# A change to a kernel

A Trainium2 kernel in Tile. Each change is traced through the code before it is run; then its result is given, and at the end why.

## The inputs

From the reference program:

~~~python
D_MODEL = 1024
BATCH = 1
SEQ = 512
DEPTH = 2
CHUNK = 64
N_META = 16
SB_HEADS = 8
SB_HEAD_DIM = 64
SB_WIDTH = SB_HEADS * SB_HEAD_DIM
CONV_CH = D_MODEL // 2
CONV_K = 31
D_FF = 2816
Q_BLOCK = 128
NORM_EPS = 1e-6
LN_EPS = 1e-5
IN_SIZES = [SB_WIDTH, SB_WIDTH, SB_WIDTH, CONV_CH, CONV_CH, D_MODEL, D_MODEL]
IN_SPLITS = [int(s) for s in np.cumsum(IN_SIZES)[:-1]]
IN_WIDTH = int(sum(IN_SIZES))
kernel_name = "hybrid_stickbreak_conformer_macaron"
_drawn_inputs = setup_inputs
def setup_inputs(seed: int = 0) -> dict:
    key = jax.random.key(seed)
    ks = iter(jax.random.split(key, 32))
    def w(shape, fan_in, scale=1.0):
        return jax.random.normal(next(ks), shape, jnp.float32) * (scale * fan_in ** -0.5)
    def gain(shape):
        return 1.0 + 0.05 * jax.random.normal(next(ks), shape, jnp.float32)
    def bias(shape):
        return 0.02 * jax.random.normal(next(ks), shape, jnp.float32)
    L_ = DEPTH
    return {
        "x": jax.random.normal(next(ks), (BATCH, SEQ, D_MODEL), jnp.float32),
        "meta": jax.random.normal(next(ks), (N_META, D_MODEL), jnp.float32),
        "ffn1_norm": gain((L_, D_MODEL)),
        "ffn1_w_gate": w((L_, D_MODEL, D_FF), D_MODEL),
        "ffn1_w_up": w((L_, D_MODEL, D_FF), D_MODEL),
        "ffn1_w_down": w((L_, D_FF, D_MODEL), D_FF),
        "mix_norm": gain((L_, D_MODEL)),
        "w_in": w((L_, D_MODEL, IN_WIDTH), D_MODEL),
        "w_attn_out": w((L_, SB_WIDTH, D_MODEL), SB_WIDTH),
        "conv_w": w((L_, CONV_K, CONV_CH), CONV_K),
        "conv_b": bias((L_, CONV_CH)),
        "conv_ln_g": gain((L_, CONV_CH)),
        "conv_ln_b": bias((L_, CONV_CH)),
        "w_conv_out": w((L_, CONV_CH, D_MODEL), CONV_CH),
        "w_out": w((L_, D_MODEL, D_MODEL), D_MODEL),
        "ffn2_norm": gain((L_, D_MODEL)),
        "ffn2_w_gate": w((L_, D_MODEL, D_FF), D_MODEL),
        "ffn2_w_up": w((L_, D_MODEL, D_FF), D_MODEL),
        "ffn2_w_down": w((L_, D_FF, D_MODEL), D_FF),
        "final_norm": gain((D_MODEL,)),
    }
def setup_inputs(seed=0):
    import zlib
    import numpy as np
    out = dict(_drawn_inputs(seed))
    spreads = {}
    factors = {'conv_b': 3.641, 'conv_ln_b': 6.856}
    for name, (base, spread) in spreads.items():
        noise = np.random.default_rng([zlib.crc32(name.encode()), seed]).standard_normal(out[name].shape)
        drawn = base * np.exp(spread * noise) if base else spread * noise
        out[name] = __import__('jax').numpy.asarray(drawn.astype(out[name].dtype))
    for name, factor in factors.items():
        out[name] = (out[name] * factor).astype(out[name].dtype)
    return out
~~~

## The kernel

This version passes the check below. Parts that the changes do not touch are left out, as marked.

~~~python
from contextlib import ExitStack, contextmanager
import concourse.bass as bass
import concourse.tile as tile
from concourse import mybir
from concourse._compat import with_exitstack
F32 = mybir.dt.float32
F32R = mybir.dt.float32r
BF16 = mybir.dt.bfloat16
AF = mybir.ActivationFunctionType
ALU = mybir.AluOpType
P = 128
D = 1024
SEQ = 512
META = 16
T = SEQ + META
HALF = T // 2
KD = D // P
DEPTH = 2
DFF = 2816
KF = DFF // P
GROUPS = ((0, 4), (4, 10), (10, 16), (16, 22))
PLAIN = 2
ORDER = (0, 4, 1, 5, 2, 6, 3, 7)
CONV = 512
TAPS = 31
PAD = TAPS - 1
LATE = 1000000
EARLY = 3000
CONV_STEP = 4
GS_FILL = ((0,), (1,), (2,3), (4,5, 6, 7))
NEG = -1e30
N_NORM = 3 * DEPTH * KD + KD
C_CONVB = N_NORM
C_LNG = C_CONVB + DEPTH * 4
C_LNB = C_LNG + DEPTH * 4
C_CONVW = C_LNB + DEPTH * 4
N_PAR = C_CONVW + DEPTH * 4 * TAPS
C_ID = 0
C_TRI = 128
C_MASK = 256
C_L4 = 496
C_MS = 752
N_CONST = 784
@with_exitstack
def kernel_body(ctx, tc, hT, par, const, wg1, wu1, wd1, win, wao, wco, wout, wg2, wu2, wd2, out):
    nc = tc.nc
    act, dve, pool, pe = nc.scalar, nc.vector, nc.gpsimd, nc.tensor
    cst = ctx.enter_context(tc.tile_pool(name="cst", bufs=1))
    hpool = ctx.enter_context(tc.tile_pool(name="hpool", bufs=1))
    upool = ctx.enter_context(tc.tile_pool(name="upool", bufs=1))
    wpool = ctx.enter_context(tc.tile_pool(name="wpool", bufs=1))
    npool = ctx.enter_context(tc.tile_pool(name="npool", bufs=1))
    spool = ctx.enter_context(tc.tile_pool(name="spool", bufs=1))
    def f(ap):
        return ap.bitcast(F32)
    def split(x, hi, lo):
        act.copy(hi, x)
        dve.tensor_tensor(out=lo, in0=x, in1=f(hi), op=ALU.subtract)
    @contextmanager
    def priority(offset):
        old = tc.cur_priority
        tc.cur_priority = max(0, old + offset)
        yield
        tc.cur_priority = old
    NOSYNC = mybir.DependencyInfo(mybir.DependencyClass.NoSync, mybir.DependencyReason.DATA)
    SETS = {AF.Ln: "natural_log_exp_and_others", AF.Exp: "natural_log_exp_and_others",
            AF.Silu: "silu_and_others", AF.Sigmoid: "sigmoid_and_others"}
    table = {"set": None, "load": None, "acts": []}
    def fn(out, in_, func, **kw):
        need = SETS[func]
        if table["set"] != need:
            load = act.preload_act_table_set(need)
            for p in table["acts"]:
                tc.add_manual_dep(load.ins, p.ins.name, NOSYNC, reason="table order")
            table.update(set=need, load=load, acts=[])
        i = act.activation(out, in_, func, **kw)
        tc.add_manual_dep(i.ins, table["load"].ins.name, NOSYNC, reason="table order")
        table["acts"].append(i)
    QUAD = ("w11", "s1", "s2", "w21", "s3", "w22", "s4")
    RAW_OF = {"w11": (0, 0), "w22": (1, 1), "w12": (0, 1), "w21": (1, 0)}
    DONE = {"w11": ("w11",), "s1": (), "s2": (), "w21": (), "s3": ("s3",), "w22": ("w22",), "s4": ("s1", "w21")}
    FULL, XO = "full", "x"
    def pv(ps, mode):
        return ps[:, :, :HALF] if mode == FULL else ps[:, 0, :SEQ]
    def sv(t, mode):
        return t[:, :T].rearrange("p (a b) -> p a b", a=2) if mode == FULL else t[:, META:T]
    def ranges(mode):
        return ((0, 0, HALF), (1, HALF, HALF)) if mode == FULL else ((0, META, SEQ),)
    def tri(t, mode):
        return t[:, :T] if mode == FULL else t[:, META:T]
    units = []
    for l in range(DEPTH):
        for fi, (wg, wu, wd) in enumerate(((wg1, wu1, wd1), (wg2, wu2, wd2))):
            if fi == 1:
                for i in range(4):
                    units += [(("b", l, i), win[l, 16 + i], 8), (("a", l, i), win[l, 12 + i], 8)]
                for i in range(4):
                    units += [(("q", l, i), win[l, i], 8), (("k", l, i), win[l, 4 + i], 8), (("v", l, i), win[l, 8 + i], 8)]
                    if i:
                        units += [(("gs", l, j), win[l, 20 + j], 8) for j in GS_FILL[i - 1]]
                units += [(("gs", l, j), win[l, 20 + j], 8) for j in GS_FILL[3]]
                units += [(("ao", l, jj), wao[l, jj], 8) for jj in range(4)]
                units += [(("gc", l, j), win[l, 28 + j], 8) for j in range(8)]
                units += [(("co", l, jj), wco[l, jj], 8) for jj in range(4)]
                units += [(("wo", l, j), wout[l, j], 8) for j in ORDER]
            for m in range(PLAIN):
                units += [((f"g{fi}", l, m), wg[l, m], 8), ((f"u{fi}", l, m), wu[l, m], 8)]
            m = PLAIN
            for gi, (m0, m1) in enumerate(GROUPS):
                while m < m1:
                    units += [((n, fi, l, m), (wg[l], wu[l], m), n) for n in QUAD]
                    m += 2
                units += [((f"d{fi}", l, gi, j), wd[l, j, :, m0:m1], m1 - m0) for j in ORDER]
    LOOK = 3
    RAW = 3
    state = {"prep": 0, "use": 0, "fetch": 0, "out": 0, "sums": 0, "raw": 1}
    ready, raws = {}, {}
    quads = {"pool": None, "of": None}
    def pieces(n, block=None):
        key, src, nk = units[n]
        if nk in QUAD:
            wg, wu, m = src
            k, c = RAW_OF[block or nk]
            return [(4 * e, 4 * e + 4, w[m + c, :, 4 * k:4 * k + 4]) for e, w in enumerate((wg, wu))]
        return [(a, b, src[:, a:b]) for a, b in (((0, 2), (2, nk)) if n == 0 else ((0, nk),))]
    fetches = []
    for n, (key, src, nk) in enumerate(units):
        if nk == "w11":
            fetches += [n, n + 5, n + 3]
        elif nk not in QUAD:
            fetches.append(n)
    def fetch():
        while state["fetch"] < len(fetches) and state["out"] < state["raw"]:
            n = fetches[state["fetch"]]
            state["fetch"] += 1
            state["out"] += 1
            raw = wpool.tile([P, 8, P], F32, tag="wr", bufs=RAW, name="wr")
            for a, b, src in pieces(n):
                nc.sync.dma_start(raw[:, a:b], src)
            raws[units[n][0]] = raw
    def fetch_sums():
        n = state["sums"]
        while n < len(units) and units[n][2] != "w11":
            n += 1
        if n == len(units) or units[n][0][1:3] != quads["of"]:
            return
        state["sums"] = n + 1
        _, *at = units[n][0]
        for name, first in (("s1", "w11"), ("s3", "w22")):
            t = quads["pool"].tile([P, 8, P], F32, tag=name, bufs=2, name=name)
            for a, b, src in pieces(n, first):
                nc.sync.dma_start(t[:, a:b], src)
            for a, b, src in pieces(n, "w12"):
                pool.dma_start(t[:, a:b], src, accum_op=ALU.add)
            raws[(name, *at)] = t
    def prep_unit():
        n = state["prep"]
        key, src, nk = units[n]
        state["prep"] += 1
        fetch()
        hi = wpool.tile([P, 8, P], F32R, tag="wh", bufs=4, name="wh")
        lo = wpool.tile([P, 8, P], F32R, tag="wl", bufs=4, name="wl")
        ready[key] = (hi, lo)
        if nk not in QUAD:
            raw = raws.pop(key)
            for a, b in ((0, 2), (2, nk)) if n == 0 else ((0, nk),):
                split(raw[:, a:b], hi[:, a:b], lo[:, a:b])
            state["out"] -= 1
        else:
            at = key[1:]
            if nk == "w11":
                fetch_sums()
            if nk in ("s2", "s4"):
                x, y = raws[("s1", *at)], raws[("w22" if nk == "s2" else "w21", *at)]
                dve.tensor_tensor(out=x, in0=x, in1=y, op=ALU.add)
            split(raws[("s1" if nk in ("s2", "s4") else nk, *at)], hi, lo)
            for d in DONE[nk]:
                del raws[(d, *at)]
                state["out"] -= d in RAW_OF
        if state["raw"] > 1:
            fetch()
    def unit(*key):
        while state["prep"] < min(len(units), state["use"] + 1 + LOOK):
            if units[state["prep"]][2] in QUAD and quads["pool"] is None:
                break
            prep_unit()
        assert units[state["use"]][0] == key, (units[state["use"]][0], key)
        state["use"] += 1
        return ready.pop(key)
    def gemm(ps, w, k0, nk, xs, mode, a=0, b=None):
        hi, lo = w
        for k in range(a, nk if b is None else b):
            xh, xl = xs[k]
            for pi, (wt, xt) in enumerate(((hi, xh), (hi, xl), (lo, xh))):
                for c, s, n in ranges(mode):
                    pe.matmul(ps[:, c, :n], wt[:, k0 + k, :], xt[:, s:s + n],
                              start=(k == 0 and pi == 0), stop=(k == nk - 1 and pi == 2))
    prm = cst.tile([P, N_PAR], F32, name="prm")
    nc.sync.dma_start(prm, par)
    h = [hpool.tile([P, T], F32, name=f"h{k}") for k in range(KD)]
    for n, k in enumerate(ORDER):
        nc.sync.dma_start(h[k], hT[:, k])
        if n in (0, 3):
            prep_unit()
    state["raw"] = RAW
    neg = cst.tile([P, N_NORM], F32, name="neg")
    dve.tensor_scalar(out=neg, in0=prm[:, :N_NORM], scalar1=-1.0, scalar2=None, op0=ALU.mult)
    cc = cst.tile([P, N_CONST], F32, name="cc")
    nc.sync.dma_start(cc, const)
    ident = cc[:, C_ID:C_ID + P]
    ones = cst.tile([P, P], F32, name="ones")
    pool.memset(ones, 1.0)
    onesm = cst.tile([P, P], F32R, name="onesm")
    dve.tensor_scalar(out=onesm, in0=ones, scalar1=-1.0, scalar2=None, op0=ALU.mult)
    trir = cst.tile([P, P], F32R, name="trir")
    dve.tensor_copy(trir, cc[:, C_TRI:C_TRI + P])
    identb = cst.tile([P, P], BF16, name="identb")
    dve.tensor_copy(identb, ident)
    maskb = cst.tile([P, 240], BF16, name="maskb")
    dve.tensor_copy(maskb, cc[:, C_MASK:C_MASK + 240])
    masksb = cst.tile([64, 32], BF16, name="masksb")
    dve.tensor_copy(masksb, cc[:64, C_MS:C_MS + 32])
    l4 = cc[:64, C_L4:C_L4 + 2 * P]
    bias = cst.tile([P, 4], F32, name="bias")
# ... lines 225 to 228 left out
    B_ONE, B_ZERO = bias[:, 2:3], bias[:, 3:4]
    def col(c):
        return prm[:, c:c + 1]
    def prepare(tp, k, ncol, st, mode=FULL, alloc=None):
        hk = tri(h[k], mode)
        uh = upool.tile([P, T], F32R, tag=f"uh{k}", bufs=1, name=f"uh{k}")
        ul = upool.tile([P, T], F32R, tag=f"ul{k}", bufs=1, name=f"ul{k}")
        act.activation(tri(uh, mode), hk, AF.Copy, scale=col(ncol + k))
        dve.scalar_tensor_tensor(out=tri(ul, mode), in0=hk, scalar=col(ncol + k), in1=f(tri(uh, mode)),
                                 op0=ALU.mult, op1=ALU.subtract)
        st.setdefault("u", {})[k] = (uh, ul)
        squares(tp, k, st, mode)
        st["ncol"] = ncol
        if alloc is not None and 0 <= k - 4 < 3:
            sums(alloc, k - 4, st, mode)
    def squares(tp, k, st, mode):
        hk = tri(h[k], mode)
        sq = tp.tile([P, T], F32, tag="nt", bufs=3, name="sq")
        act.activation(tri(sq, mode), hk, AF.Square)
        n = st["n"] = st.get("n", -1) + 1
        if n == 0:
            st["sq0"] = sq
        else:
            if n == 1:
                st["sum"] = npool.tile([P, T], F32, tag="nsum", bufs=1, name="nsum")
            a = st["sq0"] if n == 1 else st["sum"]
            eng = dve if n >= KD - 2 else pool
            eng.tensor_tensor(out=tri(st["sum"], mode), in0=tri(a, mode), in1=tri(sq, mode), op=ALU.add)
    def halves(mode):
        TH = (T if mode == FULL else SEQ) // 2
        return slice(T - 2 * TH, T - TH), slice(T - TH, T)
    def two(t, mode):
        TH = (T if mode == FULL else SEQ) // 2
        return t[:, :2 * TH].rearrange("p (a b) -> p a b", a=2)
    def stile(kk, name):
        sp, tag, bufs = ((spool, "sa", 8), (spool, "sa", 8), (spool, "sb", 4), (quads["pool"], "sc", 4))[kk]
        return sp.tile([P, T], F32R, tag=tag, bufs=bufs, name=name)
    def sums(alloc, kk, st, mode):
        a, b, ncol = kk, kk + 4, st["ncol"]
        t1, t2 = halves(mode)
        ga, gb, na = col(ncol + a), col(ncol + b), neg[:, ncol + a:ncol + a + 1]
        t, r1, r2 = (two(alloc(), mode) for _ in range(3))
        act.activation(t[:, 1], h[b][:, t2], AF.Copy, scale=gb)
        act.activation(t[:, 0], h[a][:, t2], AF.Copy, scale=ga)
        for o, x, g, y, op in ((r1[:, 0], h[a][:, t2], ga, t[:, 1], ALU.subtract),
                               (r1[:, 1], h[a][:, t1], na, r1[:, 0], ALU.add),
                               (r2[:, 0], h[a][:, t1], ga, t[:, 0], ALU.subtract),
                               (r2[:, 1], h[b][:, t1], gb, r1[:, 1], ALU.add)):
            dve.scalar_tensor_tensor(out=o, in0=x, scalar=g, in1=y, op0=ALU.mult, op1=op)
        parts = []
        for r in (r1, r2):
            hi, lo = (two(stile(kk, n), mode) for n in ("sh", "sl"))
            split(r, hi, lo)
            parts.append((hi, lo))
        st.setdefault("S", {})[kk] = parts
    def rstd_from(tp, src, ps, n, eps, epscol, mode, dst):
        for b, s, w in ranges(mode):
            pe.matmul(ps[:, b, :w], ones, src[:, s:s + w], start=True, stop=True)
        x, y = (tp.tile([P, T], F32, tag="nt", bufs=3, name="nt") for _ in range(2))
        rsqrt(sv(dst, mode), sv(x, mode), sv(y, mode), pv(ps, mode), n, eps, epscol)
    def rsqrt(r, x, y, ps, n, eps, epscol):
        fn(r, ps, AF.Ln, bias=bias[:, epscol:epscol + 1], scale=1.0 / n)
        fn(r, r, AF.Exp, bias=B_ZERO, scale=-0.5)
        dve.tensor_scalar(out=x, in0=ps, scalar1=1.0 / n, scalar2=eps, op0=ALU.mult, op1=ALU.add)
        dve.tensor_tensor(out=y, in0=r, in1=r, op=ALU.mult)
        dve.scalar_tensor_tensor(out=y, in0=y, scalar=-0.5, in1=x, op0=ALU.mult, op1=ALU.mult)
        dve.scalar_tensor_tensor(out=r, in0=y, scalar=1.5, in1=r, op0=ALU.add, op1=ALU.mult)
    def rms_rstd(tp, st, ps, mode):
        dst = npool.tile([P, T], F32, tag="rstd", bufs=1, name="rstd")
        rstd_from(tp, st["sum"], ps, D, 1e-6, 0, mode, dst)
        return dst
    def finish(fp, ptile, w, nk, xs):
        W = SEQ // 2
        st, mode, k = fin, XO, KD - 1
        pn = ptile("pb")
        sq = fp.tile([P, SEQ], F32, tag="nt", bufs=3, name="sq")
        rs = []
        for b in range(2):
            c = slice(META + b * W, META + b * W + W)
            o = slice(b * W, b * W + W)
            pd = ptile()
            hi, lo = w
            for kk in range(nk):
                xh, xl = xs[kk]
                for pi, (wt, xt) in enumerate(((hi, xh), (hi, xl), (lo, xh))):
                    pe.matmul(pd[:, 0, :W], wt[:, kk, :], xt[:, c], start=(kk == 0 and pi == 0),
                              stop=(kk == nk - 1 and pi == 2))
            if b == 0:
                for e in range(2):
                    pe.matmul(pn[:, e, :W], ones, st["sum"][:, META + e * W:META + e * W + W], start=True, stop=False)
            hk = h[k][:, c]
            dve.scalar_tensor_tensor(out=hk, in0=pd[:, 0, :W], scalar=0.5, in1=hk, op0=ALU.mult, op1=ALU.add)
            act.activation(sq[:, o], hk, AF.Square)
            act.activation(fin["hg"][:, k, o], hk, AF.Copy, scale=col(3 * DEPTH * KD + k))
            pe.matmul(pn[:, b, :W], ones, sq[:, o], start=False, stop=True)
            r, x, y = (fp.tile([P, W], F32, tag=f"f{n}", bufs=2, name=f"f{n}") for n in "rxy")
            rsqrt(r, x, y, pn[:, b, :W], D, 1e-6, 0)
            rs.append((o, r))
        for o, r in rs:
            for k0, k1, eng, q in ((0, 3, dve, nc.sync), (3, 6, dve, nc.scalar), (6, 8, pool, nc.sync)):
                t = fin["hg"][:, k0:k1, o]
                eng.tensor_tensor(out=t, in0=t, in1=r.unsqueeze(1).to_broadcast([P, k1 - k0, W]), op=ALU.mult)
                q.dma_start(out[k0:k1, :, o].rearrange("k p t -> p k t"), t)
    fin = {}
    def finish_prepare(fp, k, alloc):
        if not fin:
            fin["hg"] = fp.tile([P, KD, SEQ], F32, tag="hg", bufs=1, name="hg")
        act.activation(fin["hg"][:, k, :], tri(h[k], XO), AF.Copy, scale=col(3 * DEPTH * KD + k))
        squares(fp, k, fin, XO)
    def ffn(l, fi, st, mode, after):
        TH = (T if mode == FULL else SEQ) // 2
        t0 = T - 2 * TH
        toks = halves(mode)
        with tc.tile_pool(name=f"ffn{l}{fi}", bufs=1, reuse_waits="tile") as fp, \
                tc.tile_pool(name=f"psf{l}{fi}", bufs=2, space=bass.MemoryType.PSUM, reuse_waits="tile") as psp:
            a_parts = {}
            norm = {}
            def gtile():
                return fp.tile([P, T], F32, tag="g", bufs=3, name="g")
            first = not st
            if first:
                for k in ORDER:
                    prepare(fp, k, 0, st)
            def ptile(tag="ps"):
                return psp.tile([P, 2, 512], F32, tag=tag, bufs=2 if tag == "ps" else 1, name="p" + tag[-1])
            def parts(u, m):
                if m >= GROUPS[-1][0]:
                    pool.tensor_tensor(out=tri(u, mode), in0=tri(u, mode), in1=tri(norm["r"], mode), op=ALU.mult)
                ah = fp.tile([P, T], F32R, tag="ah", bufs=6, name="ah")
                al = fp.tile([P, T], F32R, tag="al", bufs=6, name="al")
                split(tri(u, mode), tri(ah, mode), tri(al, mode))
                a_parts[m] = (ah, al)
            def plain(tag, key, m):
                ps = ptile(tag)
                hi, lo = unit(f"{key}{fi}", l, m)
                for k in ORDER:
                    xh, xl = st["u"][k]
                    for pi, (wt, xt) in enumerate(((hi, xh), (hi, xl), (lo, xh))):
                        for e, s in enumerate(toks):
                            pe.matmul(ps[:, e, :TH], wt[:, k, :], xt[:, s], start=(k == ORDER[0] and pi == 0),
                                      stop=(k == ORDER[-1] and pi == 2))
                return ps
            def th(t):
                return t[:, t0:T].rearrange("p (a b) -> p a b", a=2)
            def gate_up(m):
                pg = plain("pe" if m else "ps", "g", m)[:, :, :TH]
                if m == 0:
                    norm["r"] = rms_rstd(fp, st, ptile("pb"), mode)
                pu = plain("pb" if m else "ps", "u", m)[:, :, :TH]
                g = gtile()
                u = fp.tile([P, T], F32, tag="up", bufs=3, name="up")
                dve.tensor_tensor(out=th(g), in0=pg, in1=th(norm["r"]), op=ALU.mult)
                fn(tri(g, mode), tri(g, mode), AF.Silu)
                dve.tensor_tensor(out=th(u), in0=pu, in1=th(g), op=ALU.mult)
                parts(u, m)
            late = []
            def quad(sp, m):
                S = st["S"]
                def x(t, k):
                    return [tuple(p[:, toks[t]] for p in st["u"][kk + 4 * k]) for kk in range(KD // 2)]
                def sx(i):
                    return [tuple(p[:, i % 2] for p in S[kk][i // 2]) for kk in range(KD // 2)]
                def products(ps, name, xs, start=False):
                    hi, lo = unit(name, fi, l, m)
                    for e in range(2):
                        for kk, (xh, xl) in enumerate(xs):
                            for pi, (wt, xt) in enumerate(((hi, xh), (hi, xl), (lo, xh))):
                                pe.matmul(ps[:, e, :TH], wt[:, 4 * e + kk, :], xt, start=start and kk == 0 and pi == 0,
                                          stop=kk == 3 and pi == 2, skip_group_check=True)
                def v(t):
                    return t[:, :, :TH]
                g = [gtile() for _ in range(2)]
                u = [fp.tile([P, T], F32, tag="up", bufs=3, name="up") for _ in range(2)]
                def out(c, n, t):
                    s = toks[t]
                    dve.tensor_tensor(out=g[n][:, s], in0=c[:, 0, :TH], in1=norm["r"][:, s], op=ALU.mult)
                    fn(g[n][:, s], g[n][:, s], AF.Silu)
                    dve.tensor_tensor(out=u[n][:, s], in0=c[:, 1, :TH], in1=g[n][:, s], op=ALU.mult)
                A = ptile()
                products(A, "w11", x(0, 0), True)
                B = ptile("pb")
                act.copy(v(B), v(A))
                G = ptile()
                products(G, "s1", sx(0), True)
                q = sp.tile([P, 2, TH], F32, tag="q", bufs=2, name="q")
                act.copy(q, v(G))
                while late:
                    parts(*late.pop())
                products(B, "s2", sx(1))
                E = ptile("pe")
                dve.scalar_tensor_tensor(out=v(E), in0=v(B), scalar=-1.0, in1=q, op0=ALU.mult, op1=ALU.add)
                products(A, "w21", x(0, 1))
                out(A, 0, 0)
                products(B, "s3", sx(2))
                c22 = sp.tile([P, 2, TH], F32, tag="c22", bufs=2, name="c22")
                dve.scalar_tensor_tensor(out=c22, in0=v(B), scalar=-1.0, in1=q, op0=ALU.mult, op1=ALU.add)
                products(E, "w22", sx(3))
                out(c22, 1, 1)
                out(E, 1, 0)
                parts(u[1], m + 1)
                products(B, "s4", x(1, 1))
                out(B, 0, 1)
                late.append((u[0], m))
            def down(gi, tp=None):
                while late:
                    parts(*late.pop())
                m0, m1 = GROUPS[gi]
                last = gi == len(GROUPS) - 1
                xs = [a_parts[m] for m in range(m0, m1)]
                nk = m1 - m0
                tags = ("ps", "ps", "pb", "pe")
                def update(j, pd):
                    if last:
                        dve.scalar_tensor_tensor(out=sv(h[j], mode), in0=pv(pd, mode), scalar=0.5, in1=sv(h[j], mode),
                                                 op0=ALU.mult, op1=ALU.add)
                        after(tp, j, gtile)
                        return
                    t = fp.tile([P, T], F32, tag="nt", bufs=3, name="dt")
                    dve.scalar_tensor_tensor(out=sv(t, mode), in0=pv(pd, mode), scalar=0.5, in1=sv(norm["r"], mode),
                                             op0=ALU.mult, op1=ALU.mult)
                    pool.tensor_tensor(out=tri(h[j], mode), in0=tri(h[j], mode), in1=tri(t, mode), op=ALU.add)
                ws = [unit(f"d{fi}", l, gi, j) for j in ORDER[:2]]
                pds = [ptile() for j in range(2)]
                for k0, k1 in ((0, nk - 2), (nk - 2, nk)):
                    for j in range(2):
                        gemm(pds[j], ws[j], 0, nk, xs, mode, k0, k1)
                for n in range(2):
                    update(ORDER[n], pds[n])
                for n, j in list(enumerate(ORDER))[2:]:
                    if last and after is finish_prepare and j == KD - 1:
                        finish(tp, ptile, unit(f"d{fi}", l, gi, j), nk, xs)
                        break
                    pd = ptile(tags[n % 4])
                    gemm(pd, unit(f"d{fi}", l, gi, j), 0, nk, xs, mode)
                    update(j, pd)
            with tc.tile_pool(name=f"quad{l}{fi}", bufs=1, reuse_waits="tile") as sp:
                quads.update(pool=sp, of=(fi, l))
                fetch_sums()
                for m in range(PLAIN):
                    if m == 0:
                        for kk in range(0 if first else 3, 4):
                            sums(gtile, kk, st, mode)
                    gate_up(m)
                m = PLAIN
                for gi, (m0, m1) in enumerate(GROUPS):
                    while m < m1:
                        quad(sp, m)
                        m += 2
                    if gi < len(GROUPS) - 1:
                        down(gi)
                quads["pool"] = None
            with tc.tile_pool(name=f"tail{l}{fi}", bufs=1, reuse_waits="tile") as tp:
                down(len(GROUPS) - 1, tp)
    PIECES = ((3, 272, 256, 0), (2, 256, 272, 112), (1, 128, 400, 112), (0, 16, 512, 128))
    def mixer(l, st, omode, after):
        last = omode == XO
        with ExitStack() as es:
            bp = es.enter_context(tc.tile_pool(name=f"mix{l}", bufs=1, reuse_waits="tile"))
# ... lines 487 to 489 left out
            def gemm_b(psp, w, k0, nk, xs, mode):
                hi, lo = w
                if psp is None:
                    z = ztile()
                    outs = [(z[:, b, :n], slice(s, s + n)) for b, s, n in ranges(mode)]
                else:
                    outs = [(psp.tile([P, 512], F32, tag="ps", name="ps")[:, :s.stop - s.start], s) for s in halves[mode]]
                for n, k in enumerate(ORDER if xs is u else range(nk)):
                    xh, xl = xs[k]
                    for pi, (wt, xt) in enumerate(((hi, xh), (hi, xl), (lo, xh))):
                        for ps, s in outs:
                            pe.matmul(ps, wt[:, k0 + k, :], xt[:, s], start=(n == 0 and pi == 0),
                                      stop=(n == nk - 1 and pi == 2))
                return outs
            def times(dst, outs, other, d0=0, taps=CONV_STEP):
                for ps, s in outs:
                    i = dve.tensor_tensor(out=dst[:, d0 + s.start:d0 + s.stop], in0=ps, in1=other[:, s], op=ALU.mult)
                last_evac[0] = i
                conv_some(taps, i)
# ... lines 509 to 511 left out
            def conv_some(n, behind):
                with priority(LATE):
                    while n and todo and todo[0][0] < len(uc):
                        i, k = todo.pop(0)
                        w0 = C_CONVW + (l * 4 + i) * TAPS
                        if k == 0:
                            ylist.append(bp.tile([P, PAD + T], F32, tag="cv", bufs=5, name=f"y{i}"))
# ... lines 519 to 525 left out
                        tc.add_manual_dep(t.ins, behind.ins.name, NOSYNC, reason="convolution in the gaps")
                        n -= 1
            def project(psp, *key, mode=FULL):
                return gemm_b(psp, unit(*key), 0, KD, u, mode)
            with tc.tile_pool(name=f"psm{l}", bufs=3, space=bass.MemoryType.PSUM, reuse_waits="tile") as psp, \
                    tc.tile_pool(name=f"psz{l}", bufs=2, space=bass.MemoryType.PSUM, reuse_waits="tile") as psz:
                def ztile():
                    return psz.tile([P, 2, 512], F32, tag="z", name="z")
                with tc.tile_pool(name=f"glu{l}", bufs=1, reuse_waits="tile") as glu:
                    for i in range(4):
                        outs = project(None, "b", l, i)
                        if i == 0:
                            rs["r"] = npool.tile([P, T], F32, tag="rstd", bufs=1, name="rstd")
                            rstd_from(glu, st["sum"], ztile(), D, 1e-6, 0, FULL, rs["r"])
                        t = glu.tile([P, T], F32, tag="tmp", bufs=3, name="tmp")
                        times(t, outs, rs["r"])
                        fn(t, t, AF.Sigmoid)
                        c = bp.tile([P, PAD + T], F32, tag="cv", bufs=5, name=f"uc{i}")
# ... lines 544 to 548 left out
                def gate_sb(j):
                    g = spool.tile([P, T], F32, tag="sa", bufs=8, name=f"gs{j}")
                    times(g, project(psp, "gs", l, j, mode=omode), rs["r"])
                    gates.append(g)
                o_parts = []
                with tc.tile_pool(name=f"att{l}", bufs=1, reuse_waits="tile") as ap_:
                    def qkv(i):
                        ts = []
                        for nm, s, mode in (("q", 0.125, omode), ("k", 1.0, FULL), ("v", 1.0, FULL)):
                            t = spool.tile([P, T], F32, tag="sb", bufs=4, name=nm + "f")
                            for ps, c in project(psp, nm, l, i, mode=mode):
                                ev = dve.scalar_tensor_tensor(out=t[:, c], in0=ps, scalar=s, in1=rs["r"][:, c],
                                                              op0=ALU.mult, op1=ALU.mult)
                            conv_some(CONV_STEP, ev)
                            ts.append(t)
                        return ts
                    def softplus(dst, z, np_):
                        act.activation(dst, z, AF.Abs)
                        fn(dst, dst, AF.Exp, bias=bias[:np_, 3:4], scale=-1.0)
                        fn(dst, dst, AF.Ln, bias=bias[:np_, 2:3], scale=1.0)
                        dve.scalar_tensor_tensor(out=dst, in0=z, scalar=0.0, in1=dst, op0=ALU.max, op1=ALU.add)
                    def attend(i, qf, kf, vf):
                        QS, KH, KL = [], [], []
                        qc = META if last else 0
                        for hh in range(2):
                            r = slice(64 * hh, 64 * hh + 64)
                            o = slice(64 - 64 * hh, 128 - 64 * hh)
                            qs = ap_.tile([P, T], F32R, tag=f"qs{hh}", bufs=1, name="qs")
                            kh = ap_.tile([P, SEQ], F32R, tag=f"kh{hh}", bufs=1, name="kh")
                            kl = ap_.tile([P, SEQ], F32R, tag=f"kl{hh}", bufs=1, name="kl")
# ... lines 579 to 596 left out
                        e4 = ap_.tile([64, 32], F32, tag="e4", bufs=2, name="e4")
                        a4 = ap_.tile([64, 32], F32, tag="a4", bufs=2, name="a4")
# ... lines 599 to 602 left out
                        corner = ap_.tile([P, 2, 16], F32, tag="corner", bufs=2, name="corner")
                        zc = zs[96:128, 0:64].rearrange("p (a b) -> p a b", a=2)[:, :, :16]
                        dve.tensor_copy(corner[96:128], zc)
                        pt = psp.tile([P, 512], F32, tag="ps", name="pt")
                        for t in range(4):
                            pe.transpose(pt[:, t * P:(t + 1) * P], vf[:, t * P:(t + 1) * P], ident)
                        v = ap_.tile([P, 4, P], F32, tag="v", bufs=2, name="v")
                        dve.tensor_copy(v.rearrange("p t c -> p (t c)"), pt)
                        vb = ap_.tile([64, 2, P], F32, tag="vb", bufs=2, name="vb")
                        pool.memset(vb, 0.0)
                        pt = psp.tile([P, 512], F32, tag="ps", name="pt2")
# ... lines 614 to 619 left out
                        oh = bp.tile([P, T], F32R, tag=f"oh{i}", bufs=1, name="oh")
                        ol = bp.tile([P, T], F32R, tag=f"ol{i}", bufs=1, name="ol")
# ... lines 622 to 625 left out
                        po = psz.tile([P, 512], F32, tag="o", bufs=1, name="po")
                        pe.matmul(po[:, 496:512], vb[:, 0, :], a4[:, :16], start=True, stop=False, skip_group_check=True)
                        later = []
                        for t, q0, n, m0 in PIECES:
# ... lines 630 to 639 left out
                            sp = ap_.tile([P, 2, 512], F32, tag="big", bufs=4, name="sp")[:, :, :n]
                            sh, sl = (ap_.tile([P, 2, n], F32R, tag=f"s{x}{t}" if t else "big", bufs=1 if t else 4,
# ... lines 642 to 655 left out
                            a = ap_.tile([P, 2, 512], F32, tag="big", bufs=4, name="a")[:, :, :n]
# ... lines 657 to 672 left out
            with tc.tile_pool(name=f"post{l}", bufs=1, reuse_waits="tile") as pp, \
                    tc.tile_pool(name=f"psq{l}", bufs=6, space=bass.MemoryType.PSUM, reuse_waits="tile") as psp:
# ... lines 675 to 682 left out
                def gtile():
                    return pp.tile([P, T], F32, tag="gc", bufs=4, name="gc")
                def gate_conv(js):
                    for j in js:
                        g = gtile() if j >= 4 else spool.tile([P, T], F32, tag="sb", bufs=4, name="gc")
                        times(g, gemm_b(psp, unit("gc", l, j), 0, KD, u, omode), rs["r"])
                        gcs.append(g)
                def chan_sum(ts):
                    s = npool.tile([P, T], F32, tag="nsum", bufs=1, name="lsum")
                    pool.tensor_tensor(out=tri(s, omode), in0=tri(ts[0], omode), in1=tri(ts[1], omode), op=ALU.add)
                    for t in ts[2:]:
                        pool.tensor_tensor(out=tri(s, omode), in0=tri(s, omode), in1=tri(t, omode), op=ALU.add)
                    return s
# ... lines 696 to 698 left out
                ps = psp.tile([P, 2, 512], F32, tag="ln", bufs=1, name="ps_ln")
# ... lines 700 to 702 left out
                for i in range(4):
                    dve.scalar_tensor_tensor(out=sv(ylist[i], omode), in0=pv(ps, omode), scalar=-1.0 / CONV,
                                             in1=sv(ylist[i], omode), op0=ALU.mult, op1=ALU.add)
                    q = pp.tile([P, T], F32, tag="nt", bufs=3, name="lsq")
# ... lines 707 to 710 left out
                ps = psp.tile([P, 2, 512], F32, tag="ln", bufs=1, name="ps_ln")
                lr = pp.tile([P, T], F32, tag="lr", bufs=1, name="lr")
                rstd_from(pp, s, ps, CONV, 1e-5, 1, omode, lr)
                yc = []
                for i in range(4):
                    y = tri(ylist[i], omode)
                    dve.tensor_tensor(out=y, in0=y, in1=tri(lr, omode), op=ALU.mult)
                    sg = tri(pp.tile([P, T], F32, tag="nt", bufs=3, name="sg"), omode)
# ... lines 719 to 722 left out
                    yh = pp.tile([P, T], F32R, tag=f"yh{i}", bufs=1, name="yh")
                    yl = pp.tile([P, T], F32R, tag=f"yl{i}", bufs=1, name="yl")
# ... lines 725 to 730 left out
                for jj in range(4):
                    w = unit("co", l, jj)
                    for e in range(2):
# ... lines 734 to 739 left out
                        mh = mp.tile([P, T], F32R, tag=f"{mt}h{j}", bufs=1, name="mh")
                        ml = mp.tile([P, T], F32R, tag=f"{mt}l{j}", bufs=1, name="ml")
# ... lines 742 to 747 left out
    st = {}
# ... lines 749 to 759 left out
        st = st3
def kernel(**inputs):
# ... lines 762 to 765 left out
    def tiles(w, group=1):
        L, K, N = w.shape
        kt, nt = K // P, N // P
        w = w.reshape(L, kt, P, nt // group, group, P).transpose(0, 3, 2, 4, 1, 5)
        return np.ascontiguousarray(w.reshape(L, nt // group, P, group * kt, P))
    def chan(v):
        return v.reshape(-1, P).T
    hT = np.concatenate([a["meta"], a["x"][0]], axis=0).T.reshape(KD, P, T).transpose(1, 0, 2)
    norms = np.stack([a["ffn1_norm"], a["mix_norm"], a["ffn2_norm"]], axis=1)
    cw = a["conv_w"].reshape(DEPTH, TAPS, 4, P).transpose(3, 0, 2, 1).reshape(P, -1)
    par = np.concatenate([chan(norms), chan(a["final_norm"]), chan(a["conv_b"]), chan(a["conv_ln_g"]),
                          chan(a["conv_ln_b"]), cw], axis=1)
# ... lines 778 to 784 left out
    for e in range(2):
# ... lines 786 to 788 left out
        const[r, C_MS:C_MS + 32] = np.tile(const[:16, C_MASK + 112:C_MASK + 128], (1, 2))
# ... lines 790 to 798 left out
    for k in list(arrays):
        arrays[k] = np.ascontiguousarray(arrays[k])
        args.append(nc.dram_tensor(k, arrays[k].shape, F32, kind="ExternalInput").ap())
    args.append(nc.dram_tensor("outT", (KD, P, SEQ), F32, kind="ExternalOutput").ap())
# ... lines 803 to 808 left out
~~~

## The check

Each version is built for the chip and then run in the instruction-level simulator with its race detector on. The run must end, and the outputs must be finite and agree with the reference within bounds. A version can fail by a data race, a semaphore race, a deadlock, NaN or inf, wrong values, a read of memory that it has not written, or a refusal by the build. The simulator fills memory that was never written with NaN and refuses most reads of bytes that still belong to an earlier tile. Tile gives a tile its slot at its first write; tiles of one tag take their slots in the order in which the code first writes them, while other ready work may be reordered; a deadlock over slots is found when the kernel is built.

## Change 1, to the kernel above

~~~diff
--- before.py
+++ after.py
@@ -21,6 +21,7 @@
 GROUPS = ((0, 4), (4, 10), (10, 16), (16, 22))
 PLAIN = 2
 ORDER = (0, 4, 1, 5, 2, 6, 3, 7)
+BEGIN = ((0, 1), (1, 2), (2, 4), (4, 6), (6, 8))
 CONV = 512
 TAPS = 31
 PAD = TAPS - 1
@@ -113,7 +114,7 @@
                 units += [((f"d{fi}", l, gi, j), wd[l, j, :, m0:m1], m1 - m0) for j in ORDER]
     LOOK = 3
     RAW = 3
-    state = {"prep": 0, "use": 0, "fetch": 0, "out": 0, "sums": 0, "raw": 1}
+    state = {"prep": 0, "use": 0, "fetch": 0, "out": 0, "sums": 0}
     ready, raws = {}, {}
     quads = {"pool": None, "of": None}
     def pieces(n, block=None):
@@ -122,7 +123,7 @@
             wg, wu, m = src
             k, c = RAW_OF[block or nk]
             return [(4 * e, 4 * e + 4, w[m + c, :, 4 * k:4 * k + 4]) for e, w in enumerate((wg, wu))]
-        return [(a, b, src[:, a:b]) for a, b in (((0, 2), (2, nk)) if n == 0 else ((0, nk),))]
+        return [(0, nk, src[:, :nk])]
     fetches = []
     for n, (key, src, nk) in enumerate(units):
         if nk == "w11":
@@ -130,7 +131,7 @@
         elif nk not in QUAD:
             fetches.append(n)
     def fetch():
-        while state["fetch"] < len(fetches) and state["out"] < state["raw"]:
+        while state["fetch"] < len(fetches) and state["out"] < RAW:
             n = fetches[state["fetch"]]
             state["fetch"] += 1
             state["out"] += 1
@@ -163,8 +164,7 @@
         ready[key] = (hi, lo)
         if nk not in QUAD:
             raw = raws.pop(key)
-            for a, b in ((0, 2), (2, nk)) if n == 0 else ((0, nk),):
-                split(raw[:, a:b], hi[:, a:b], lo[:, a:b])
+            split(raw[:, :nk], hi[:, :nk], lo[:, :nk])
             state["out"] -= 1
         else:
             at = key[1:]
@@ -177,8 +177,7 @@
             for d in DONE[nk]:
                 del raws[(d, *at)]
                 state["out"] -= d in RAW_OF
-        if state["raw"] > 1:
-            fetch()
+        fetch()
     def unit(*key):
         while state["prep"] < min(len(units), state["use"] + 1 + LOOK):
             if units[state["prep"]][2] in QUAD and quads["pool"] is None:
@@ -196,13 +195,16 @@
                     pe.matmul(ps[:, c, :n], wt[:, k0 + k, :], xt[:, s:s + n],
                               start=(k == 0 and pi == 0), stop=(k == nk - 1 and pi == 2))
     prm = cst.tile([P, N_PAR], F32, name="prm")
-    nc.sync.dma_start(prm, par)
+    nc.scalar.dma_start(prm[:, :N_NORM], par[:, :N_NORM])
     h = [hpool.tile([P, T], F32, name=f"h{k}") for k in range(KD)]
-    for n, k in enumerate(ORDER):
-        nc.sync.dma_start(h[k], hT[:, k])
-        if n in (0, 3):
-            prep_unit()
-    state["raw"] = RAW
+    begin = [wpool.tile([P, 8, P], F32, tag="wr", bufs=RAW, name="wr") for _ in range(3)]
+    for a, b in BEGIN:
+        for k in range(a, b):
+            nc.sync.dma_start(h[k], hT[:, k])
+        for raw, (_, src, _) in zip(begin, units):
+            nc.sync.dma_start(raw[:, a:b], src[:, a:b])
+    state.update(prep=3, use=3, fetch=3)
+    nc.sync.dma_start(prm[:, N_NORM:], par[:, N_NORM:])
     neg = cst.tile([P, N_NORM], F32, name="neg")
     dve.tensor_scalar(out=neg, in0=prm[:, :N_NORM], scalar1=-1.0, scalar2=None, op0=ALU.mult)
     cc = cst.tile([P, N_CONST], F32, name="cc")
@@ -263,24 +265,30 @@
     def stile(kk, name):
         sp, tag, bufs = ((spool, "sa", 8), (spool, "sa", 8), (spool, "sb", 4), (quads["pool"], "sc", 4))[kk]
         return sp.tile([P, T], F32R, tag=tag, bufs=bufs, name=name)
-    def sums(alloc, kk, st, mode):
+    def sums(alloc, kk, st, mode, which=(0, 1)):
         a, b, ncol = kk, kk + 4, st["ncol"]
         t1, t2 = halves(mode)
         ga, gb, na = col(ncol + a), col(ncol + b), neg[:, ncol + a:ncol + a + 1]
-        t, r1, r2 = (two(alloc(), mode) for _ in range(3))
-        act.activation(t[:, 1], h[b][:, t2], AF.Copy, scale=gb)
-        act.activation(t[:, 0], h[a][:, t2], AF.Copy, scale=ga)
-        for o, x, g, y, op in ((r1[:, 0], h[a][:, t2], ga, t[:, 1], ALU.subtract),
-                               (r1[:, 1], h[a][:, t1], na, r1[:, 0], ALU.add),
-                               (r2[:, 0], h[a][:, t1], ga, t[:, 0], ALU.subtract),
-                               (r2[:, 1], h[b][:, t1], gb, r1[:, 1], ALU.add)):
-            dve.scalar_tensor_tensor(out=o, in0=x, scalar=g, in1=y, op0=ALU.mult, op1=op)
-        parts = []
-        for r in (r1, r2):
+        S = st.setdefault("S", {}).setdefault(kk, {})
+        for i in which:
+            t, r = (two(alloc(), mode) for _ in range(2))
+            if i == 0:
+                act.activation(t[:, 0], h[b][:, t2], AF.Copy, scale=gb)
+                rows = ((h[a][:, t2], ga, t[:, 0], ALU.subtract), (h[a][:, t1], na, r[:, 0], ALU.add))
+            else:
+                act.activation(t[:, 0], h[a][:, t2], AF.Copy, scale=ga)
+                act.activation(t[:, 1], h[b][:, t1], AF.Copy, scale=gb)
+                rows = ((h[a][:, t1], ga, t[:, 0], ALU.subtract),)
+            for n, (x, g, y, op) in enumerate(rows):
+                dve.scalar_tensor_tensor(out=r[:, n], in0=x, scalar=g, in1=y, op0=ALU.mult, op1=op)
             hi, lo = (two(stile(kk, n), mode) for n in ("sh", "sl"))
+            if i:
+                for y in (s2,) if len(which) == 2 else (f(S[0][0]), f(S[0][1])):
+                    dve.tensor_tensor(out=r[:, 1], in0=t[:, 1], in1=y[:, 1], op=ALU.add)
+                    t = r
+            s2 = r
             split(r, hi, lo)
-            parts.append((hi, lo))
-        st.setdefault("S", {})[kk] = parts
+            S[i] = (hi, lo)
     def rstd_from(tp, src, ps, n, eps, epscol, mode, dst):
         for b, s, w in ranges(mode):
             pe.matmul(ps[:, b, :w], ones, src[:, s:s + w], start=True, stop=True)
@@ -346,9 +354,6 @@
             def gtile():
                 return fp.tile([P, T], F32, tag="g", bufs=3, name="g")
             first = not st
-            if first:
-                for k in ORDER:
-                    prepare(fp, k, 0, st)
             def ptile(tag="ps"):
                 return psp.tile([P, 2, 512], F32, tag=tag, bufs=2 if tag == "ps" else 1, name="p" + tag[-1])
             def parts(u, m):
@@ -370,19 +375,47 @@
                 return ps
             def th(t):
                 return t[:, t0:T].rearrange("p (a b) -> p a b", a=2)
-            def gate_up(m):
-                pg = plain("pe" if m else "ps", "g", m)[:, :, :TH]
-                if m == 0:
-                    norm["r"] = rms_rstd(fp, st, ptile("pb"), mode)
-                pu = plain("pb" if m else "ps", "u", m)[:, :, :TH]
+            def evac(m, pg, pu):
                 g = gtile()
                 u = fp.tile([P, T], F32, tag="up", bufs=3, name="up")
                 dve.tensor_tensor(out=th(g), in0=pg, in1=th(norm["r"]), op=ALU.mult)
                 fn(tri(g, mode), tri(g, mode), AF.Silu)
                 dve.tensor_tensor(out=th(u), in0=pu, in1=th(g), op=ALU.mult)
                 parts(u, m)
+            def head():
+                pg = plain("ps", "g", 0)
+                norm["r"] = rms_rstd(fp, st, ptile("pe"), mode)
+                sums(gtile, 3, st, mode)
+                evac(0, pg[:, :, :TH], plain("ps", "u", 0)[:, :, :TH])
+                pg = plain("pb", "g", 1)
+                evac(1, pg[:, :, :TH], plain("pe", "u", 1)[:, :, :TH])
+            def first_head():
+                ws = [tuple(wpool.tile([P, 8, P], F32R, tag=n, bufs=4, name=n) for n in ("wh", "wl")) for _ in begin]
+                pss = [ptile(t) for t in ("ps", "ps", "pb")]
+                for a, b in BEGIN:
+                    for k in range(a, b):
+                        prepare(fp, k, 0, st)
+                    for raw, (hi, lo) in zip(begin, ws):
+                        split(raw[:, a:b], hi[:, a:b], lo[:, a:b])
+                    for k in range(a, b):
+                        xh, xl = st["u"][k]
+                        for ps, (hi, lo) in zip(pss, ws):
+                            for pi, (wt, xt) in enumerate(((hi, xh), (hi, xl), (lo, xh))):
+                                for e, s in enumerate(toks):
+                                    pe.matmul(ps[:, e, :TH], wt[:, k, :], xt[:, s], start=(k == 0 and pi == 0),
+                                              stop=(k == KD - 1 and pi == 2))
+                norm["r"] = rms_rstd(fp, st, ptile("pe"), mode)
+                g = fp.tile([P, T], F32, tag="up", bufs=3, name="up")
+                act.copy(th(g), pss[2][:, :, :TH])
+                for kk in range(KD // 2):
+                    sums(gtile, kk, st, mode, (0,))
+                evac(0, pss[0][:, :, :TH], pss[1][:, :, :TH])
+                evac(1, th(g), plain("pb", "u", 1)[:, :, :TH])
+            def rest():
+                for kk in range(KD // 2):
+                    sums(gtile, kk, st, mode, (1,))
             late = []
-            def quad(sp, m):
+            def quad(sp, m, between=None):
                 S = st["S"]
                 def x(t, k):
                     return [tuple(p[:, toks[t]] for p in st["u"][kk + 4 * k]) for kk in range(KD // 2)]
@@ -415,6 +448,8 @@
                 while late:
                     parts(*late.pop())
                 products(B, "s2", sx(1))
+                if between:
+                    between()
                 E = ptile("pe")
                 dve.scalar_tensor_tensor(out=v(E), in0=v(B), scalar=-1.0, in1=q, op0=ALU.mult, op1=ALU.add)
                 products(A, "w21", x(0, 1))
@@ -464,15 +499,11 @@
             with tc.tile_pool(name=f"quad{l}{fi}", bufs=1, reuse_waits="tile") as sp:
                 quads.update(pool=sp, of=(fi, l))
                 fetch_sums()
-                for m in range(PLAIN):
-                    if m == 0:
-                        for kk in range(0 if first else 3, 4):
-                            sums(gtile, kk, st, mode)
-                    gate_up(m)
+                (first_head if first else head)()
                 m = PLAIN
                 for gi, (m0, m1) in enumerate(GROUPS):
                     while m < m1:
-                        quad(sp, m)
+                        quad(sp, m, rest if first and m == PLAIN else None)
                         m += 2
                     if gi < len(GROUPS) - 1:
                         down(gi)
~~~

### Trace

1. Hunks in order.
   - `BEGIN` is added: five ranges covering k = 0..7.
   - `state["raw"]` goes; `fetch` is bounded by `RAW`.
   - `pieces` and `prep_unit` lose the n == 0 split, and `fetch()` at the end of `prep_unit` is unconditional.
   - `prm` is loaded in two parts, and three `wr` tiles `begin` are loaded by hand in pieces beside h. `prep`, `use` and `fetch` are set to 3.
   - `sums` gains `which`; its rows and its tiles of the alloc tag change.
   - The `prepare` loop moves within `ffn`, into `first_head`. `gate_up` becomes `evac`, `head`, `first_head`; `rest` and `between` are added, touching PSUM tags ps, pb, pe and SBUF tags g, up, wh, wl, sa, sb, sc.

2. Unit bookkeeping. With PLAIN=2, units 0..3 are g0/m0, u0/m0, g0/m1, u0/m1, and unit 4 is w11 of m=2. `zip(begin, units)` therefore binds `begin` to g/0, u/0, g/1, and `zip(pss, ws)` keeps that order: pss[0] is gate 0, pss[1] is up 0, pss[2] is gate 1. `evac(0, pss[0], pss[1])` matches. The next call is `plain("pb", "u", 1)`, whose key ("u0",0,1) is units[3][0], with use = 3. The assertion holds. `fetches` starts 0,1,2,3,4,9,7,11, so `fetch`=3 names unit 3.

3. Slots of wr. Does "out" = 0 while three `begin` tiles exist oversubscribe the tag? The first `fetch()` comes in `unit("u0",0,1)`, after every split of `begin` has been written in the code. It loads 3, 4, 9 (out=3), and these wait for the splits of the three `begin` slots, which depend only on DMAs already issued. Prep 3 drops out to 2 and fetches 7; prep 4 (w11) drops it to 2 and fetches 11 into a slot that a finished split frees. Prep 6 (s2) reads w22, which is unit 9, already fetched. There is no cycle.

4. Slots of wh/wl, bufs 4. `first_head` takes three of each. Then `unit` preps while prep < min(len, 3+1+3)=7, that is units 3, 4, 5, 6. Unit 3 takes the fourth slot; 4, 5, 6 take the slots of `ws`, whose last readers are the matmuls of the BEGIN loop, earlier in program order on PE. Those matmuls need only `ws`, uh/ul and fresh PSUM, so they finish.

5. Written bytes. Ranges (0,1),(1,2),(2,4),(4,6),(6,8) cover all eight k of h, raw, hi and lo, with no overlap. In each trip `prepare` writes uh/ul for k in a..b, the splits write hi/lo[:, a:b], and only then do matmuls read k in a..b. For k=0 start is on pi=0 only; for k=7 stop is on pi=2. Each e of a [P,2,512] F32 tile is one 2 KiB bank, and TH=264 columns fit, so a start for one e or one tile does not clear another's bits: the Trainium skill states that first_mm clears the bank on the quadrants written, and nothing shares that bank.

6. prm. `col(ncol+k)` with ncol=0 and `neg` read columns below N_NORM, written by the scalar-queue DMA. The conv columns come from the later sync DMA. The two regions are disjoint and together whole. Which queue issues these two DMAs sets no order for the reads of `prm`, but Tile records each read after the DMA that writes those bytes.

7. Squares. The order is now k=0..7 instead of ORDER. `squares` counts n, not k: n=0 keeps sq0, n=1 starts the sum, n=6 and 7 go to dve. The nt ring of 3 has sq0 freed at n=1. `st["sum"]` is complete before `rms_rstd`. Only the summation order differs.

8. PSUM tags in `first_head`: ps, ps, pb, then pe for the rstd: 2·2+2+2 banks = 8. The second pb tile, for unit 3, needs pss[2] released; `act.copy(th(g), pss[2][:, :, :TH])` is its only reader and stands earlier. In `head`: ps, pe, ps, pb, and pe again after rsqrt has read it. The quad's A, pb and pe tiles follow the `evac` reads. ScalarE reading PSUM and writing fp32 SBUF is legal.

9. up ring, bufs 3. The copy of gate 1 is the first, u of evac 0 the second, u of evac 1 the third. The copy stays live until evac 1's first multiply, and evac 1's u is written after that into a third slot. The quad's u[0] takes the copy's slot. t0=0 in FULL, so `th(g)` is the whole tile.

10. `sums` algebra. Old: r1 = (a2−b2, r1[0]−a1), r2 = (a1−a2, b1+r1[1]). New i=0: t[0]=gb·b2, r[0]=ga·a2−t[0], r[1]=na·a1+r[0]. The same. New i=1: t[0]=ga·a2, t[1]=gb·b1, r[0]=ga·a1−t[0], and r[1]=t[1]+y[1]. With both parts, y is `s2`, the i=0 r. With `(1,)`, y runs over `f(S[0][0])` then `f(S[0][1])`; the first trip gives b1+hi, then `t = r` makes the second add lo in place. hi+lo restores r1[1] up to the rounding of lo, far below the hi error that the split exists to remove. The in-place add has identical in and out addresses.

11. Name lookups. `S[0]` inside `sums` is `st["S"][kk][0]`, a (hi, lo) pair of `two` views; `f` is already applied to such views in `split`. In `which=(1,)`, `s2` is not evaluated, because the conditional picks the other tuple. `quad` reads `S[kk][i // 2][...]` through `S = st["S"]`, a dict of dicts, where a list of lists was indexed before: `for hi, lo in S[kk][i//2]`-like use is `tuple(p[:, i % 2] for p in S[kk][i // 2])`, so a key 0 or 1 works. sx(0), sx(1) use key 0, ready from `first_head`; sx(2), sx(3) use key 1.

12. Is key 1 there in time? `between()` runs after `products(B, "s2", sx(1))` and before s3 and w22 with sx(2), sx(3). At the later quads `between` is None and key 1 remains. For ffns that are not first, kk 0..2 come from `prepare` with alloc and kk=3 from `head`, all with both parts.

13. g ring, bufs 3. With both parts, the live set peaks at s2, t, r of i=1: three; the i=1 r reuses the slot of the i=0 t, whose last reader is the first row. In `rest`, four calls write t and r in pairs. The quad's `g = [gtile() ...]` calls come before `rest`, but g[0] is first written in `out(A, 0, 0)`, after it, so neither holds a slot while `rest` turns the ring. The last earlier holder, evac 1's g, is done after its u multiply. Nothing in `rest` waits on quad products: it needs h, prm and S key 0.

14. sa/sb/sc totals. `first_head` takes 4 sa, 2 sb, 2 sc; `rest` takes the same again: 8, 4, 4, the bufs exactly. kk=3 uses `quads["pool"]`, set by `quads.update` before `first_head`. h is first changed by `down(0)`, after `rest` in program order, so `rest` reads the original h.

15. Mixer callers of `sums` draw four tiles a call, not three. The printed `gtile` there has bufs 4 against a peak of three live tiles. Where the gates' last readers stand is partly left out, but their gc/co units precede the wo units, so nothing visible blocks.

16. Table order. `fn` sees Ln, Exp in `rsqrt`, then Silu for evac 0 and 1; each load depends on acts traced before it. The `sums` Copy activations carry no table edge. `head` has the same sequence, so no edge points backwards.

17. Weighing. No printed line produces a missing write, a slot cycle or a changed value. The riskiest new access is sx(2)/sx(3) reading S key 1 made late; `if between: between()` before the s3 products closes it, with g[0]'s first write falling after `rest`. The forecast is a pass, with the residual risk in slot interplay within the unseen mixer lines.

Verdict before the run: it passes the check (chance of passing: 89 in 100).

### Result

The version passed the check.

## Why change 1 passed

A near version deadlocked:

~~~text
DeadlockException: Deadlock detected!
Tile g_423 (needed by I-425, InstTensorScalarPtr from kernel.py::283) is waiting for a slot of tag 'g' (without tag= or offset=, a tile's tag is its name) of pool 'ffn00' (bufs=3); all of that tag's slots are held by g_405, g_414, g_422.
Tile s1_1005 (needed by I-1006, InstDMACopy from kernel.py::153) is waiting for a slot of tag 's1' (without tag= or offset=, a tile's tag is its name) of pool 'quad00' (bufs=2); all of that tag's slots are held by s1_140, s1_468.
[cut]
~~~

From that version to this one:

~~~diff
--- before.py
+++ after.py
@@ -283,8 +283,9 @@
                 dve.scalar_tensor_tensor(out=r[:, n], in0=x, scalar=g, in1=y, op0=ALU.mult, op1=op)
             hi, lo = (two(stile(kk, n), mode) for n in ("sh", "sl"))
-            if i == 0:
-                S["r"] = r
-            else:
-                dve.tensor_tensor(out=r[:, 1], in0=t[:, 1], in1=S.pop("r")[:, 1], op=ALU.add)
+            if i:
+                for y in (s2,) if len(which) == 2 else (f(S[0][0]), f(S[0][1])):
+                    dve.tensor_tensor(out=r[:, 1], in0=t[:, 1], in1=y[:, 1], op=ALU.add)
+                    t = r
+            s2 = r
             split(r, hi, lo)
             S[i] = (hi, lo)
~~~

The tightest place is the `g` ring, bufs=3, while `first_head` calls `sums(gtile, kk, st, mode, (0,))` four times. `rest` needs the i=0 result again much later.

The near version kept it with `S["r"] = r` until `S.pop("r")`, which holds one `g` slot per kk. At kk=0 and kk=1 two r tiles stay held; at kk=2 the t tile takes the third slot, and r's first row must read that t, so r finds no slot. The message fits: `g_423` waits in an `InstTensorScalarPtr`, with `g_405`, `g_414` and `g_422` holding all three. They are likely r of kk=0, r of kk=1 and t of kk=2; the numbers 422 and 423 are adjacent. The `s1_1005` wait likely follows from it.

The passing version reads `(f(S[0][0]), f(S[0][1]))` instead. Those tiles live in `sa`, `sb` or `sc` for the quads anyway, so each r is last read by `split(r, hi, lo)` and its slot returns. `s2` serves only the call with both parts, where s2, t and r make exactly three.

The deciding rule, a tag's slot being held until its tile's last access, comes from the message and Tile's slot allocation.

On a chip. No chip run of this version is shown, and a pass in the simulator leaves that open.

The trace in hindsight. The forecast was right. One detail is false: step 11 says that a list of lists was indexed before, while `st.setdefault("S", {})[kk] = parts` had made a dict of lists; the indexing `S[kk][i // 2]` works on both, so nothing follows from it.

Step 13 came nearest: it counted the `g` ring for a call with both parts and for `rest`, but not the four `(0,)` calls of `first_head`, where the near version deadlocked. Recounted, each such call needs two slots and returns both after `split`. Step 10 treated `f(S[0][0])`, `f(S[0][1])` only as a rounding question, though that read is what frees the slot. Step 17 put the main risk on when key 1 is made.

Step 15 rested partly on left-out mixer lines; the result settles that doubt, along with the wr, wh and up rings.

To carry over. When a computation is split so that a second call reuses the first call's result, count the slots that the kept result holds across every first call, and check whether it can be rebuilt from tiles that stay live anyway.
